# A change to a kernel

A Trainium2 kernel in raw Bass. Each change is traced through the code before it is run; then its result is given, and at the end why.

## The inputs

From the reference program:

~~~python
D_MODEL = 1024
BATCH = 1
SEQ = 1024
DEPTH = 1
CHUNK = 64
PLE_DIM = 256
HEAD_DIM = 64
SWA_HEADS = 8
SWA_KV_HEADS = 2
SWA_GROUP = SWA_HEADS // SWA_KV_HEADS
WINDOW = 128
SWA_BLOCK = WINDOW
FOX_HEADS = 8
FOX_BLOCK = 128
D_FF = 4 * D_MODEL
N_BRANCH = 2
RMS_EPS = 1e-6
SWA_Q = SWA_HEADS * HEAD_DIM
SWA_KV = SWA_KV_HEADS * HEAD_DIM
FOX_W = FOX_HEADS * HEAD_DIM
GATE_W = N_BRANCH * D_MODEL
SPLIT_POINTS = tuple(np.cumsum([SWA_Q, SWA_KV, SWA_KV, FOX_W, FOX_W, FOX_W, FOX_HEADS]).tolist())
D_IN = SPLIT_POINTS[-1] + GATE_W
N_MIXERS = 2
N_POOL_LAYERS = (DEPTH + N_MIXERS - 1) // N_MIXERS
N_GLA_LAYERS = DEPTH // N_MIXERS
POOL_WIDTH = D_MODEL
POOL_WINDOWS = (2, 4, 8, 16)
POOL_GROUPS = len(POOL_WINDOWS)
POOL_GROUP_DIM = POOL_WIDTH // POOL_GROUPS
GLA_HEADS = 4
GLA_KEY_WIDTH = D_MODEL // 2
GLA_VALUE_WIDTH = D_MODEL
GLA_HEAD_K = GLA_KEY_WIDTH // GLA_HEADS
GLA_HEAD_V = GLA_VALUE_WIDTH // GLA_HEADS
GLA_GATE_RANK = 16
GLA_GATE_NORMALIZER = 16.0
def setup_inputs(seed=0):
    out = dict(first_inputs(seed))
    for name, value in second_inputs(seed + 1).items():
        if name != "x":
            out[name + "_2"] = value
    return out
def setup_inputs(seed=0):
    import zlib
    import numpy as np
    out = dict(_drawn_inputs(seed))
    spreads = {}
    factors = {'g_mix': 7.282,
     'swa_sinks': 8.0,
     'g_mlp': 3.03,
     'g_ple': 8.0,
     'norm_w_2': 4.33,
     'pool_group_b_2': 5.348,
     'final_norm_w_2': 2.831}
    for name, (base, spread) in spreads.items():
        noise = np.random.default_rng([zlib.crc32(name.encode()), seed]).standard_normal(out[name].shape)
        drawn = base * np.exp(spread * noise) if base else spread * noise
        out[name] = __import__('jax').numpy.asarray(drawn.astype(out[name].dtype))
    for name, factor in factors.items():
        out[name] = (out[name] * factor).astype(out[name].dtype)
    return out
~~~

## The kernel

This version passes the check below. Parts that the changes do not touch are left out, as marked.

~~~python
from contextlib import ExitStack
import numpy as np
import concourse.bass as bass
from concourse import mybir
F32 = mybir.dt.float32
F32R = mybir.dt.float32r
ALU = mybir.AluOpType
ACT = mybir.ActivationFunctionType
P = 128
D = 1024
NT = 8
EPS = 1e-6
FAR = 1e38
K = 1024
# ... lines 15 to 20 left out
    def of(self, *key):
        return self.sem, self.place[key]
    def up(self, *key):
        assert self.keys[self.n] == key, (self.keys[self.n], key)
        self.n += 1
        return self.sem, self.step
    def all(self):
        return self.sem, self.end
# ... lines 29 to 31 left out
    def wait_ge(self, sem, n):
        if self.met.get(id(sem), 0) < n:
            self.met[id(sem)] = n
            self.eng.wait_ge(sem, n)
def build(nc, A, out):
    ctx = ExitStack()
    with ctx:
        def new_sem(name):
            return ctx.enter_context(nc.semaphore(name))
        def signal(name, keys):
            return Signal(new_sem(name), keys)
        def follows(prior, keys):
            return Signal(prior.sem, keys, prior.step, prior.end)
        def landing(name, keys):
            return Signal(new_sem(name), keys, 16)
# ... lines 47 to 49 left out
        def at(name, off, shape, dt=F32):
            n = int(np.prod(shape[1:])) * 4
            assert off + n <= SIZE, (name, off, n)
            return nc.alloc_sbuf_tensor_at(name, list(shape), dt, offset=ARENA0 + off)
# ... lines 54 to 61 left out
        GB = at("GB", o, [P, D])
        o += 4096
        OH = o
        H = at("H", OH, [P, NT, D])
        OU = OH + 32 * K
        UH = at("UH", OU, [P, NT, D], F32R)
        UL = at("UL", OU + 32 * K, [P, NT, D], F32R)
        OX = OU + 64 * K
# ... lines 70 to 73 left out
        PS = ctx.enter_context(nc.psum_tensor("PS", [P, 8, 512], F32))
        def bank(b, n=512):
            return PS[:, b, 0:n]
# ... lines 77 to 84 left out
        out_v = out.rearrange("b (t p) d -> p (b t) d", p=P)
# ... lines 86 to 92 left out
        w_pi, w_gr, w_po = mat("pool_in_w_2"), mat("pool_group_w_2"), mat("pool_out_w_2")
# ... lines 94 to 102 left out
        qa_d, qb_d, kb_d = (scratch(n, [4, 2, P, D]) for n in ("qa", "qb", "kb"))
# ... lines 104 to 122 left out
            def at(self, k, c0, c1):
                (r, s), a = ring(self.load_of(k)), (k % self.per) * self.width
                return RH[r][:, s, a + c0:a + c1], RL[r][:, s, a + c0:a + c1]
        def slab512(w, r0, c0, nk=8):
            idx = []
            for j in range(nk // 2):
                src = w[r0 + 256 * j:r0 + 256 * j + 256, c0:c0 + 512].rearrange("(k p) c -> p k c", p=P)
                idx.append(load([(lambda s: s.rearrange("p (k c) -> p k c", k=2), src)], 1024))
            return Slab(idx, 2, 512)
# ... lines 132 to 151 left out
        S_qb = slab512(w_in, 0, 768)
        S_kb = slab512(w_in, 0, 1280)
        S_vb = slab512(w_in, 0, 1792)
        S_y = [(slab512(w_fx, 0, 512 * j, 4), slab512(w_sa, 0, 512 * j, 4)) for j in range(2)]
        S_mx = [slab512(w_mix, 0, 512 * j) for j in range(2)]
# ... lines 157 to 163 stand in the diff
        w_high, w_low = signal("w_high", [(i,) for i in range(NL)]), signal("w_low", [(i,) for i in range(NL)])
        w_used = new_sem("w_used")
        used = {}
        ts = range(NT)
        consts_in, gain_in = landing("consts_in", [("c",)]), landing("gain_in", [(n,) for n in ("mix", "mlp", "ple", "final", "out")])
        gain2_in = landing("gain2_in", [("pool",)])
        small_in = landing("small_in", [(n,) for n in ("inv", "bf", "snk", "pgb", "psc")])
        x_in = [landing(f"x_in{t}", [(n,) for n in ("norm", "mix", "h2_out", "h2_in")]) for t in ts]
        late_first = [4, 5, 6, 7, 0, 1, 2, 3]
# ... lines 173 to 179 stand in the diff
        normed = signal("normed", [(s, t) for s in orders for t in orders[s]])
        turned, u_high = signal("turned", turns), signal("u_high", turns)
        u_low = signal("u_low", [v for v in turns if v[0] != "mlp"])
        def turned_before(s, t):
# ... lines 184 to 189 left out
        XT = [at(f"XT{i}", OX + 4096 * i, [P, D]) for i in ts]
        XM = [at(f"XM{i}", 8 * K + 4096 * i, [P, D]) for i in range(2)]
        XS = [at(f"XS{i}", OX + 48 * K + 4096 * i, [P, D]) for i in range(2)]
# ... lines 193 to 196 left out
        spill_sum, spill_high, spill_low = signal("spill_sum", spills), signal("spill_high", spills), signal("spill_low", spills)
# ... lines 198 to 206 left out
        each = [(t,) for t in ts]
# ... lines 208 to 218 left out
        QS = at("QS", OH, [P, 4, D], F32R)
        BIAS = at("BIAS", OX + 48 * K, [P, 8, 256])
        T = [at(f"T{i}", OH + (16 + 4 * i) * K, [P, D]) for i in range(2)]
        PRH, PRL = (at(f"PR{n}", OH + (24 + 4 * i) * K, [P, 2, 512], F32R) for i, n in enumerate("HL"))
        OA = [at("OA0", OX + 24 * K, [P, 2, D]), at("OA1", OX + 40 * K, [P, 2, D])]
# ... lines 224 to 230 stand in the diff
        w_end = [len(w_tiles[i]) - 1 for i in wins]
        def window_events():
            found = []
            for i in wins:
                at_ = 10 + 5.55 * i + 3 * (i // NT)
# ... lines 236 to 244 left out
        SWA = window_events()
# ... lines 246 to 258 left out
        w_biased = signal("w_biased", [(i, r, x) for i, r in of_kind(SWA, "bias") for x in range(2)])
        w_topped, w_shifted, w_sunk = (signal(n, of_kind(SWA, "maximum")) for n in ("w_topped", "w_shifted", "w_sunk"))
        w_sinked = signal("w_sinked", [(i,) for i, r in of_kind(SWA, "probs") if r == 0])
        w_expd = signal("w_expd", [(i, a) for i, r in of_kind(SWA, "probs") for a in (2 * r, 2 * r + 1)])
        w_summed, w_inverted = (signal(n, of_kind(SWA, "inverse")) for n in ("w_summed", "w_inverted"))
        w_normed = signal("w_normed", of_kind(SWA, "norm"))
        w_turned, w_phigh, w_plow = (signal(n, of_kind(SWA, "turn")) for n in ("w_turned", "w_phigh", "w_plow"))
# ... lines 266 to 268 left out
        def quarter(name, off, j, k, dt=F32):
            return at(name, off, [P, 8, 1024], dt)[:, 4 * j:4 * j + 4, 512 * k:512 * k + 512]
        def block(name, off, dt=F32):
            return at(name, off, [P, 4, 512], dt)[:, :, :]
# ... lines 273 to 315 left out
        VB = at("VB", OH, [P, 8, NT, P], F32R)
# ... lines 317 to 321 left out
        PFH, PFL = (at(f"PF{n}", OU + 40 * K + 8 * K * i, [P, 4, 512], F32R) for i, n in enumerate("HL"))
# ... lines 323 to 409 left out
        by_token = [(c, t) for c in range(2) for t in ts]
        mix_sum, mix_added = signal("mix_sum", by_token), signal("mix_added", by_token)
        class Kind:
            def __init__(self, p, bank, fresh):
                self.p, self.bank, self.fresh = p, bank, fresh
# ... lines 415 to 457 left out
        wb_in = [follows(spill_out[i], [(u,) for u in units]) for i in range(4)]
        wf_sum_first = follows(f_topped, [(0, v[0]) for v in first_sums])
        wf_sum = follows(o_low_end, [(u, v[0]) for u in range(1, 8) for v in sums_of(u)])
        all_steps = [(n,) for n in range(n_steps)]
        wf_high, wf_low = follows(f_expd, all_steps), follows(f_biased, all_steps)
        WH = [block(f"WH{i}", (32 * K, 40 * K)[i], F32R) for i in range(2)]
        made = [(n,) for n in range(n_steps) if not loaded(n)]
        af_high, af_low = follows(f_high, made), follows(f_inverted, made)
# ... lines 466 to 476 left out
        hid_sum = follows(tok_sum, [(u, v) for u in range(1, 8, 2) for v in ("S1", "S3", "S2", "S4")])
# ... lines 478 to 489 left out
        st_sum = follows(f_scored, [(n, s) for n in range(n_steps) for s in range(4)])
# ... lines 491 to 495 left out
        ff_into_h = follows(y_first, into_h_keys)
# ... lines 497 to 504 left out
        quarters = [(j, hf) for j in range(2) for hf in range(2)]
# ... lines 506 to 512 left out
        YH = [at(f"YH{i}", (OH, 0)[i], [P, 4, D], F32R) for i in range(2)]
        YL = [at(f"YL{i}", (OH, 0)[i] + 16 * K, [P, 4, D], F32R) for i in range(2)]
        YF = [at(f"YF{i}", (OH, 0)[i] + 16 * K, [P, 4, D]) for i in range(2)]
        PLH, PLL = (at(f"PL{n}", 32 * K + 8 * K * i, [P, 2, D], F32R) for i, n in enumerate("HL"))
        WN = [at(f"WN{i}", OX + 48 * K + 4160 * i, [P, 1040]) for i in range(2)]
        tiles = [(g, j) for g in range(4) for j in range(2)]
        po_first = [(0, 0), (1, 0), (0, 1), (1, 1)]
# ... lines 520 to 537 stand in the diff
            return pl_added.of(*pl_keys[n]) if n < 8 else pl_added_end.of(n - 8)
        u_bank = {}
        for t in ts:
            after = (t, t + 1) if t <= 4 else ((4, 5), (6, 7), (4, 5))[t - 5]
# ... lines 542 to 547 left out
        def tensor(pe):
# ... lines 549 to 551 left out
            def take(b, *by):
                if b in bank_by:
                    on.wait_ge(*bank_by[b])
                bank_by[b] = by
            def transposes(b, blocks):
                for n, src in enumerate(blocks):
                    ins = pe.transpose(PS[:, b, P * n:P * n + P], src, ident)
# ... lines 559 to 568 left out
            def products(groups, ks, release=(), between=None):
                for k in ks:
                    for n, (o_ap, slab, operands, ready, sums, key) in enumerate(groups):
                        ld = slab.load_of(k)
                        on.wait_ge(*w_low.of(ld))
                        on.wait_ge(*ready(k))
                        (sh, sl), (mh, ml) = operands(k)
                        first, last = k == ks[0], k == ks[-1]
                        done = n == len(groups) - 1 and slab in release and (last or slab.load_of(k + 1) != ld)
                        pe.matmul(o_ap, sh, mh, start=first, stop=False)
                        pe.matmul(o_ap, sh, ml, start=False, stop=False)
                        ins = pe.matmul(o_ap, sl, mh, start=False, stop=last)
                        if last and sums is not None:
                            ins.then_inc(*sums.up(*key))
                            if done:
                                used[ld] = sums.of(*key)
                        elif done:
                            n_used[0] += 1
                            ins.then_inc(w_used, 1)
                            used[ld] = (w_used, n_used[0])
                    if between and k in between:
                        between[k]()
# ... lines 591 to 593 left out
            def by_columns(slab, j, half, b, sums, key, ready, hi=UH, lo=UL, cols=(0, 512)):
                t0, t1 = 512 * half + cols[0], 512 * half + cols[1]
# ... lines 596 to 618 left out
            for t in ts:
# ... lines 620 to 622 left out
                for k in range(8):
# ... lines 624 to 627 left out
                    w_hi, _ = S_ms.at(k, 128, 264)
                    o_both = PS[:, b, 0:272].rearrange("p (a c) -> p a c", a=2)
                    if k < 7:
                        pe.matmul(o_both, UH[:, k, tok], both, start=(k == 0), stop=False)
                        ins = pe.matmul(PS[:, b, 0:136], UL[:, k, tok], w_hi, start=False, stop=False)
# ... lines 633 to 661 left out
            def window(kind, i, r):
                g, n, last = i // NT, i % NT, w_end[i]
                if kind == "scores":
                    b, s0 = 4 + r, P * w_tiles[i][0]
# ... lines 666 to 672 stand in the diff
                                            KD[:, g, part, s0:s0 + 256], start=(part == 0), stop=(part == 1))
                    ins.then_inc(*w_scored.up(i, r))
                elif kind == "turn":
                    w = P * len(w_tiles[i])
# ... lines 677 to 680 left out
                elif kind == "values":
                    if r == 0:
                        take(7, *w_added.of(i, 1))
                    on.wait_ge(*w_plow.of(i, r))
# ... lines 685 to 691 left out
            for n in g_steps:
                fresh = g_order[n][1] not in g_goes_on
                (mh, ml), wl = g_side(n), g_form(n)[1]
                for s in range(4):
# ... lines 696 to 700 left out
                    for k in range(4):
# ... lines 702 to 704 left out
                        ins = pe.matmul(bank(s), wl[:, k, q], mh[:, k, :], start=False, stop=(k == 3), skip_group_check=True)
# ... lines 706 to 850 left out
            for g in range(4):
                su, sg, sw = S_pi[g]
# ... lines 853 to 867 left out
                else:
# ... lines 869 to 872 left out
                    for n, (j, hf) in enumerate(quarters):
                        take(4 - b0 + n, *silu_done.of(g, j, hf))
                    products([columns(sg, g, j, hf, 4 - b0 + 2 * j + hf, ps_sum) for j, hf in quarters], range(8), [sg])
                b0 = 4 * (g % 2)
                for n, (j, hf) in enumerate(quarters):
# ... lines 878 to 895 stand in the diff
            def copy(dst, src, **more):
                return act.activation(dst, src, ACT.Copy, **more)
            def split_to(last):
                while n_split[0] <= min(last, NL - 1):
                    i = n_split[0]
                    n_split[0] += 1
                    n, (r, s) = loads[i][1], ring(i)
                    on.wait_ge(*raw_in[s].of(i, len(loads[i][0]) - 1))
                    copy(RH[r][:, s, 0:n], RAW[r][:, s, 0:n]).then_inc(*w_high.up(i))
            def square(s, t, junk, src):
                act.activation(junk, src, ACT.Square, accum_out=ssq[:, t:t + 1]).then_inc(*squared.up(s, t))
# ... lines 907 to 1210 left out
            def pooled(g, j):
# ... lines 1212 to 1214 left out
                if (g, j) != (0, 0):
                    on.wait_ge(*po_low.of(*tiles[2 * g + j - 1]))
                copy(WN[0][:, 16:1040], PS[:, b:b + 2, :].rearrange("p b c -> p (b c)")).then_inc(*po_copied.up(g, j))
                on.wait_ge(*po_main.of(g, j))
                on.wait_ge(*po_fixed.of(g, j))
                if g:
                    on.wait_ge(*pr_sum.of(g - 1, 1, 1))
                copy(PLH[:, j, :], WN[g % 2][:, 16:1040]).then_inc(*po_high.up(g, j))
            def silu(g, j, hf):
                tile = 2 * g + j
                on.wait_ge(*ps_sum.of(g, j, hf))
                for t in ts:
                    on.wait_ge(*x_in[t].of("h2_out"))
# ... lines 1228 to 1237 stand in the diff
            split_to(S_pi[0][1].idx[1])
            u_hi("pool", 7)
            for g in range(4):
                su, sg, sw = S_pi[g]
                if g == 0:
# ... lines 1243 to 1265 stand in the diff
            def less(dst, src, high):
                return dve.tensor_tensor(dst, src, high.bitcast(F32), ALU.subtract)
            def split_to(last):
                while n_split[0] <= min(last, NL - 1):
                    i = n_split[0]
                    n_split[0] += 1
                    n, (r, s) = loads[i][1], ring(i)
                    on.wait_ge(*w_high.of(i))
                    less(RL[r][:, s, 0:n], RAW[r][:, s, 0:n], RH[r][:, s, 0:n]).then_inc(*w_low.up(i))
            def scaled(t, dst, src, gain):
                return dve.scalar_tensor_tensor(out=dst, in0=src, scalar=rst[:, t:t + 1], in1=gain, op0=ALU.mult, op1=ALU.mult)
# ... lines 1277 to 1281 left out
            def norm(s, t, gain=GB):
                on.wait_ge(*rooted.of(s, t))
                if s == "mix":
                    on.wait_ge(*gain_in.of("mix"))
                    dst = XT[t]
                else:
                    on.wait_ge(*(gain2_in.of("pool") if s == "pool" else gain_in.of(s)))
                    on.wait_ge(*turned_before(s, t))
                    dst = (XM if s == "mlp" else XS)[t % 2]
# ... lines 1291 to 1561 left out
            def into_h(c, t, b, sums, dst, added, *key):
                d = slice(512 * c, 512 * c + 512)
                on.wait_ge(*sums)
                dve.tensor_tensor(dst[:, t, d], bank(b), dst[:, t, d], ALU.add).then_inc(*added.up(*key))
# ... lines 1566 to 1652 left out
            dve.tensor_tensor(UB[0, 0], UB[0, 1], UB[0, 0], ALU.subtract).then_inc(*tok_sum.up("T1"))
            on.wait_ge(*tok_sum.of("T1"))
            dve.tensor_tensor(T2F, UB[1, 1], UB[0, 0], ALU.subtract).then_inc(*tok_sum.up("T2"))
# ... lines 1656 to 1660 left out
            dve.tensor_tensor(UB[1, 0], T2F, UB[1, 0], ALU.subtract).then_inc(*tok_sum.up("T4"))
            dve.tensor_tensor(UB[0, 1], UB[1, 1], UB[0, 1], ALU.subtract).then_inc(*tok_sum.up("T3"))
# ... lines 1663 to 1788 left out
            def pooled(g, j):
# ... lines 1790 to 1792 left out
                for n in range(g + 1):
                    src, dst, s = WN[n % 2], WN[(n + 1) % 2], 1 << n
                    if s in (1, 4):
                        on.wait_ge(*ready)
                        dve.tensor_tensor(dst[:, 16:1040], src[:, 16:1040], src[:, 16 - s:1040 - s], ALU.add).then_inc(
                            *shift_dve.up(g, j, s))
                    ready = (shift_dve if s in (1, 4) else shift_pool).of(g, j, s)
                src, dst = WN[(g + 1) % 2], WN[g % 2]
                on.wait_ge(*ready)
                dve.scalar_tensor_tensor(out=dst[:, 32:1040], in0=src[:, 32:1040], scalar=1.0 / w, in1=u[:, 16:1024], op0=ALU.mult,
                                         op1=ALU.subtract).then_inc(*po_main.up(g, j))
                on.wait_ge(*small_in.all())
                dve.tensor_tensor(dst[:, 16:32], src[:, 16:32], INV[:, g, :], ALU.mult).then_inc(*po_edge.up(g, j))
                on.wait_ge(*po_edge.of(g, j))
# ... lines 1807 to 1812 stand in the diff
            u_lo("pool", 6)
            split_to(S_pi[0][1].idx[1])
            u_lo("pool", 7)
            for g in range(4):
                su, sg, sw = S_pi[g]
                if g == 0:
                    split_to(sg.idx[-1] + 4)
                    on.wait_ge(*turned.of("pool", 7, 1))
                    for n in range(2):
# ... lines 1822 to 1827 stand in the diff
                    split_to(sg.idx[-1] + 4)
                for j, hf in quarters:
                    tile = 2 * g + j
                    z = YF[tile // 4][:, tile % 4, 512 * hf:512 * hf + 512]
# ... lines 1832 to 1865 stand in the diff
                on.wait_ge(*squared.of(s, t))
                pool.tensor_scalar(rms[:, t:t + 1], ssq[:, t:t + 1], 1.0 / D, EPS, ALU.mult, ALU.add).then_inc(*meaned.up(s, t))
                on.wait_ge(*meaned.of(s, t))
                on.wait_ge(*half_set.of())
# ... lines 1870 to 1922 left out
            for n, (name, dst, a, b, op) in enumerate(first_sums):
# ... lines 1924 to 1932 left out
                pool.tensor_tensor(WF[place[dst]], WF[place[a]], WF[place[b]], op).then_inc(*wf_sum_first.up(0, name))
# ... lines 1934 to 1937 left out
            for t in late_first:
                on.wait_ge(*pl_gated.of(0, t))
                pool.tensor_tensor(H[:, t, 0:512], H[:, t, 0:512], SG[t % 4][:, :], ALU.add).then_inc(*pl_added.up(0, t))
            for s, t in squares[24:40]:
                root(s, t)
            for g, j in tiles:
                for n in (1, 3):
                    if n <= g:
                        src, dst, s = WN[n % 2], WN[(n + 1) % 2], 1 << n
# ... lines 1947 to 1953 stand in the diff
            def fetch(first, last=None):
                for i in range(first, first + 1 if last is None else last + 1):
                    r, s = ring(i)
                    if before_in_slot(i) is not None:
                        on.wait_ge(*used[before_in_slot(i)])
                    for n, (view, src) in enumerate(loads[i][0]):
                        sp.dma_start(view(RAW[r][:, s, :]), src).then_inc(*raw_in[s].up(i, n))
            def fetch_after(slab):
                end = (NL if slab.idx[0] >= N1 else N1) - 1
                fetch(slab.idx[0] + NRING, min(slab.idx[-1] + NRING, end))
            def x_to_h(t, what):
                sp.dma_start(H[:, t, :], x_v[:, t, :]).then_inc(*x_in[t].up(what))
            def gain(name, key):
                sp.dma_start(GB[:, :], row(name)).then_inc(*gain_in.up(key))
            def spill(v):
# ... lines 1969 to 1971 left out
                dst = spill_to[name][0][j, :, :, 512 * h:512 * h + 512].rearrange("a p c -> p a c")
# ... lines 1973 to 1976 left out
            def stack(dst, src, j, r, sig, *keys):
                own = slice(64 * r, 64 * r + 64)
                for part in range(2):
                    sp.dma_start(dst[64 * part:64 * part + 64, :].bitcast(F32), src[j, part, own, :]).then_inc(*sig.up(*keys[part]))
# ... lines 1981 to 1997 left out
            def store_block(name):
                on.wait_ge(*u_low.of("mix", 7, 1))
                for m, v in enumerate(u_quarter(*u_blocks[name])):
                    sp.dma_start(ug_d[name][m].rearrange("p (k c) -> p k c", k=4), v.bitcast(F32)).then_inc(*ug_out.up(name, m))
            def store_turned(name):
                on.wait_ge(*t_low.of(name))
                for m, v in enumerate((TH, TUL[:, t_place[name], :, :])):
                    sp.dma_start(ug_d[name][m].rearrange("p (k c) -> p k c", k=4), v.bitcast(F32)).then_inc(*t_out.up(name, m))
            def gate_block(u, name):
                i, j = int(name[1]) - 1, int(name[2]) - 1
                c = 2312 + D * u + 512 * i
                src = w_in[512 * j:512 * j + 512, c:c + 512]
                sp.dma_start(g_spot[0][g_place[u][name]], src.rearrange("(k p) c -> p k c", p=P)).then_inc(*gw_in[name].up(u))
# ... lines 2011 to 2017 stand in the diff
            store_block("B11")
            for v in spills[4:8]:
                spill(v)
            store_block("B12")
# ... lines 2022 to 2056 left out
            for n in g_steps:
                u, p = g_order[n]
                for s in range(4):
# ... lines 2060 to 2069 left out
                    if s == 1 and n == 13:
                        load_again("B21")
                    if (n, s) == (0, 1):
                        for v in spill_out:
                            on.wait_ge(*v.all())
# ... lines 2075 to 2081 stand in the diff
                if n == 9:
                    fetch(S_vb.idx[0], S_vb.idx[1])
                elif n == 12:
                    fetch(S_vb.idx[2], S_vb.idx[3])
# ... lines 2086 to 2088 left out
            def rows_free():
                on.wait_ge(*used[S_vb.idx[1]])
# ... lines 2091 to 2229 left out
            sp.dma_start(PST[:, :, :], p_v).then_inc(*p_in.up())
            def store_h2(t):
                on.wait_ge(*h2_normed.of(t))
                sp.dma_start(h2_d[:, t, :], H[:, t, :]).then_inc(*x_in[t].up("h2_out"))
            on.wait_ge(*st_sum.of(55, 3))
            sp.dma_start(GB2[:, :], row("norm_w_2")).then_inc(*gain2_in.up("pool"))
            on.wait_ge(*normed.of("ple", 3))
            gain("g_final", "final")
            fetch_after(S_pl[0][0])
            fetch_after(S_pl[0][1])
            for t in range(6):
                store_h2(t)
            fetch_after(S_pl[1][0])
# ... lines 2243 to 2261 stand in the diff
        @block.tensor
        def _(eng):
            tensor(eng)
        @block.scalar
        def _(eng):
            scalar(eng)
        @block.vector
        def _(eng):
            vector(eng)
        @block.gpsimd
        def _(eng):
            gpsimd(eng)
        @block.sync
        def _(eng):
# ... lines 2276 to 2295 left out
def kernel(**inputs):
# ... lines 2297 to 2307 left out
    for key, a in arrays.items():
        args[key[3:]] = nc.dram_tensor(key, a.shape, mybir.dt.from_np(a.dtype), kind="ExternalInput").ap()
# ... lines 2310 to 2313 left out
~~~

## The check

Each version is built for the chip and then run in the instruction-level simulator with its race detector on. The run must end, and the outputs must be finite and agree with the reference within bounds. A version can fail by a data race, a semaphore race, a deadlock, NaN or inf, wrong values, a read of memory that it has not written, or a refusal by the build. The simulator fills memory that was never written with NaN and refuses most reads of bytes that still belong to an earlier tile. The race detector takes semaphore waits and drains, with what follows from them, as order. Queue order serves between TensorE's matmuls and transposes, except in the row-tile case below; on another engine it does not order a compute instruction's write after an earlier compute instruction's read, whatever the distance. It also counts as data races, when nothing orders them, two engines on one PSUM bank and 32-partition quadrant, reads included; two matmuls from different row tiles of one tiling mode into one bank and quadrant; and two Pool instructions in which different Q7 cores both read or both write the same 16 partitions, the cores being counted from each operand's start partition. A wait on an engine's compute instruction covers its earlier compute instructions. Most reads of SBUF or PSUM bytes last written under another tensor's name are refused, padding included.

## Change 1, to the kernel above

~~~diff
--- before.py
+++ after.py
@@ -157,7 +157,6 @@
         N1 = len(loads)
         S_pl = [(slab512(w_pg, 0, 512 * c), slab512(w_pp, 0, 512 * c, 2)) for c in range(2)]
         S_pi = [(slab256(w_pi, 0, 256 * g), slab256(w_pi, 0, D + 256 * g), slab256(w_gr, 256 * g, 0, 2)) for g in range(4)]
-        S_po = [slab512(w_po, 0, 512 * j) for j in range(2)]
         NL = len(loads)
         raw_in = [landing(f"raw_in{s}", [(i, n) for i in range(NL) if ring(i)[1] == s for n in range(len(loads[i][0]))])
                   for s in range(NRING)]
@@ -173,7 +172,7 @@
         orders = {"mix": ts, "mlp": ts, "ple": late_first, "pool": ts}
         squares = [(s, t) for s in ("mix", "mlp", "ple") for t in orders[s]]
         squares += [("final", 0)] + [v for t in range(1, NT) for v in (("final", t), ("pool", t - 1))] + [("pool", 7)]
-        squares += [("out", t) for t in ts]
+        squares += [("out", t) for t in late_first]
         squared, meaned, rooted = signal("squared", squares), signal("meaned", squares), signal("rooted", squares)
         half_set = signal("half_set", [()])
         turns = [(s, t, q) for s in orders for t in orders[s] for q in range(2)]
@@ -224,7 +223,7 @@
         TMP = [at(f"TMP{i}", OGB + 2048 * i, [P, 512]) for i in range(2)]
         GST = [at(f"GST{i}", OX + 32 * K + 2048 * i, [P, 512]) for i in range(4)]
         mx, nm, es, den = (F[:, 16 * i:16 * i + 16] for i in range(4))
-        qs_in = [landing(f"qs_in{g}", [(a, n) for a in range(4) for n in range(2)]) for g in range(2)]
+        qs_in = [[landing(f"qs_in{g}{r}", [(a, n) for a in (2 * r, 2 * r + 1) for n in range(2)]) for r in range(2)] for g in range(2)]
         bias_in = landing("bias_in", [()])
         wins = range(2 * NT)
         w_tiles = [((i % NT - 1, i % NT) if i % NT else (0,)) for i in wins]
@@ -520,18 +519,47 @@
         pu_sum = signal("pu_sum", [(0, j, hf) for j, hf in po_first] + [(g, *v) for g in range(1, 4) for v in quarters])
         ps_sum = signal("ps_sum", [(0, 0, 0), (0, 1, 0), (0, 0, 1), (0, 1, 1)] + [(g, *v) for g in range(1, 4) for v in quarters])
         parts = [(g, *v) for g in range(4) for v in quarters]
-        pr_sum, silu_open, silu_done, mixed_done, y_high, y_low = (
-            follows(v, parts) for v in (spill_sum, spill_high, spill_low, w_biased, w_expd, w_plow))
+        pr_sum, silu_open, silu_done = (follows(v, parts) for v in (spill_sum, spill_high, spill_low))
+        last_parts = [(3, j, hf) for hf in range(2) for j in range(2)]
+        mixed_done = follows(w_biased, parts[:12] + last_parts)
+        y_high, y_low = (follows(v, [(g, j) for g in range(2) for j in range(2)]) for v in (w_expd, w_plow))
         po_copied, po_main, po_edge, po_fixed, po_high, po_low = (
             follows(v, tiles) for v in (w_sinked, w_topped, w_summed, w_inverted, w_phigh, w_added))
         shift_dve = signal("shift_dve", [(g, j, s) for g, j in tiles for s in (1, 4) if s < 2 << g])
         shift_pool = signal("shift_pool", [(g, j, s) for g, j in tiles for s in (2, 8) if s < 2 << g])
         pads_set = signal("pads_set", [(0,), (1,)])
         H2 = at("H2", OU, [P, NT, D])
-        RES = [at(f"RES{i}", OU + 32 * K + 4096 * i, [P, D]) for i in range(4)]
-        po_sum, out_added = signal("po_sum", by_token), signal("out_added", by_token)
-        res_normed = signal("res_normed", each)
-        res_out = [landing(f"res_out{i}", [(t,) for t in ts if t % 4 == i]) for i in range(4)]
+        po_kinds = [Kind(1, 0, True), Kind(2, 4, True), Kind(4, 4, True), Kind(6, 0, False), Kind(7, 0, False), Kind(5, 4, True),
+                    Kind(3, 4, False)]
+        o_steps = range(7)
+        po_sum = follows(st_sum, [(n, s) for n in o_steps for s in range(4)])
+        out_added = follows(ff_into_h, [(n, s, x) for n in (1, 0, 2, 3, 4, 5, 6) for s in range(4) for x in range(2 if n == 4 else 1)])
+        def out_freed(n, s):
+            return out_added.of(n, s, 1 if n == 4 else 0)
+        def halved(name, off, half, dt=F32):
+            return at(name, off, [P, 4, D], dt)[:, :, 512 * half:512 * half + 512]
+        OB11, OB12 = halved("OB11", OH, 1), halved("OB12", 0, 0)
+        OB21, OT2, OB22 = (block(n, OU + (32 + 8 * i) * K) for i, n in enumerate(("OB21", "OT2", "OB22")))
+        o_wide = [OB11, OB21, OB21, OT2, OB12, OB11, OB22]
+        OWH = [block(f"OWH{i}", OX + 12 * K * i, F32R) for i in range(2)]
+        o_wide_lo = [block("OWL0", OX + 24 * K, F32R), block("OWL1", OX + 36 * K, F32R), block("OWL2", OU + 32 * K, F32R),
+                     block("OWL3", OU + 40 * K, F32R), halved("OWL4", 0, 0, F32R), halved("OWL5", OH, 1, F32R),
+                     block("OWL6", OU + 48 * K, F32R)]
+        po_in = {n: follows(wb_in[i], [()]) for i, n in enumerate(("B11", "B12", "B21", "B22"))}
+        pw_sum = follows(wf_sum, [("T1",), ("T2",), ("T4",), ("T3",)])
+        pw_high, pw_low = (follows(v, [(n,) for n in o_steps]) for v in (wf_high, wf_low))
+        OA11, OA21, OA12, OA22 = (halved(n, off + 16 * K, i % 2) for i, (n, off) in enumerate(
+            (("OA11", OH), ("OA21", OH), ("OA12", 0), ("OA22", 0))))
+        o_tok = [OA11, OA12, OA22, OA22, OA21, OA11, OA12]
+        OTH = [halved("OTH0", OH, 0, F32R), block("OTH1", OU + 56 * K, F32R), block("OTH2", 32 * K, F32R)]
+        o_tok_lo = [halved("OTL0", 0, 1, F32R), block("OTL1", OX + 48 * K, F32R), block("OTL2", 40 * K, F32R),
+                    halved("OTL3", 0, 1, F32R), halved("OTL4", OH + 16 * K, 1, F32R), halved("OTL5", OH + 16 * K, 0, F32R),
+                    halved("OTL6", 16 * K, 0, F32R)]
+        pt_sum = follows(hid_sum, [(v,) for v in ("S3", "S2", "S1", "S4")])
+        pt_high, pt_low = (follows(v, [(n,) for n in o_steps[1:]]) for v in (af_high, af_low))
+        JK = [at(f"JK{i}", OX + 36 * K + 4096 * i, [P, D]) for i in range(2)]
+        res_normed = signal("res_normed", [(t,) for t in late_first])
+        res_out = [landing(f"res_out{i}", [(t,) for t in late_first if t % 4 == i]) for i in range(4)]
         def both_of(v, e):
             return v.rearrange("p (j r c) -> p j r c", j=2, r=2)[:, :, e, :]
         def pl_free(n):
@@ -666,7 +694,7 @@
                     take(b, *w_biased.of(i, r, 1))
                     on.wait_ge(*kd_low.all())
                     on.wait_ge(*kd_high.all())
-                    on.wait_ge(*qs_in[g].all())
+                    on.wait_ge(*qs_in[g][r].all())
                     for x in range(2):
                         for part in range(2):
                             ins = pe.matmul(PS[:, b, 256 * x:256 * x + 256], QS[:, 2 * r + x, P * n:P * n + P],
@@ -878,18 +906,20 @@
                     take(b0 + n, *mixed_done.of(g, j, hf))
                 products([by_columns(sw, j, hf, b0 + n, pr_sum, (g, j, hf), lambda k: po_low.of(g, k), PLH, PLL)
                           for n, (j, hf) in enumerate(quarters)], range(2), [sw])
-            def way_out(c, t):
-                d = slice(P * t, P * t + P)
-                return (bank(t), S_po[c], lambda k: ((YH[k // 4][:, k % 4, d], YL[k // 4][:, k % 4, d]), S_po[c].at(k, 0, 512)),
-                        lambda k: y_low.of(k // 2, k % 2, t // 4), po_sum, (c, t))
-            for c in range(2):
-                for t0 in (0, 4):
-                    for t in range(t0, t0 + 4):
-                        take(t, *out_added.of(c, t))
-                        if c:
-                            products([way_out(c, t)], range(8), [S_po[c]] if t == 7 else ())
-                    if not c:
-                        products([way_out(c, t) for t in range(t0, t0 + 4)], range(8), [S_po[c]] if t0 else ())
+            for n in o_steps:
+                kind = po_kinds[n]
+                for s in range(4):
+                    b, q = kind.bank + s, slice(P * s, P * s + P)
+                    take(b, *out_freed(n, s))
+                    on.wait_ge(*pw_low.of(n))
+                    on.wait_ge(*(pt_low.of(n) if n else y_low.of(1, 1)))
+                    for k in range(4):
+                        sh, sl = OTH[n % 3][:, k, q], o_tok_lo[n][:, k, q]
+                        mh, ml = OWH[n % 2][:, k, :], o_wide_lo[n][:, k, :]
+                        pe.matmul(bank(b), sh, mh, start=(k == 0 and kind.fresh), stop=False, skip_group_check=True)
+                        pe.matmul(bank(b), sh, ml, start=False, stop=False, skip_group_check=True)
+                        ins = pe.matmul(bank(b), sl, mh, start=False, stop=(k == 3), skip_group_check=True)
+                    ins.then_inc(*po_sum.up(n, s))
         def scalar(act):
             on = Waits(act)
             n_split = [0]
@@ -1228,10 +1258,31 @@
                 on.wait_ge(*normed.of("pool", 7))
                 act.activation(YF[tile // 4][:, tile % 4, 512 * hf:512 * hf + 512], bank(4 - 4 * (g % 2) + 2 * j + hf),
                                ACT.Sigmoid).then_inc(*silu_open.up(g, j, hf))
-            def mixed(g, j, hf):
-                tile, d = 2 * g + j, slice(512 * hf, 512 * hf + 512)
-                on.wait_ge(*mixed_done.of(g, j, hf))
-                copy(YH[tile // 4][:, tile % 4, d], YF[tile // 4][:, tile % 4, d]).then_inc(*y_high.up(g, j, hf))
+            def mixed(g, j):
+                tile = 2 * g + j
+                on.wait_ge(*mixed_done.of(g, j, 0))
+                copy(OTH[0][:, tile, :], OA11[:, tile, :]).then_inc(*y_high.up(g, j))
+            def out_wide_high(n):
+                if n == 0:
+                    on.wait_ge(*po_in["B11"].of())
+                    on.wait_ge(*used[S_pi[2][2].idx[0]])
+                    on.wait_ge(*used[S_pi[3][0].idx[0]])
+                elif n == 1:
+                    on.wait_ge(*po_in["B21"].of())
+                    on.wait_ge(*used[S_pi[3][1].idx[0]])
+                    on.wait_ge(*used[S_pi[3][1].idx[1]])
+                else:
+                    on.wait_ge(*(po_in["B22"].of() if n == 6 else pw_sum.of({2: "T4", 3: "T2", 4: "T3", 5: "T1"}[n])))
+                    on.wait_ge(*po_sum.of(n - 2, 3))
+                copy(OWH[n % 2], o_wide[n]).then_inc(*pw_high.up(n))
+            def out_tok_high(n):
+                if n < 3:
+                    on.wait_ge(*mixed_done.of(3, 1, n - 1))
+                    on.wait_ge(*ps_sum.of(3, 1, 1))
+                else:
+                    on.wait_ge(*pt_sum.of({3: "S2", 4: "S3", 5: "S1", 6: "S4"}[n]))
+                    on.wait_ge(*po_sum.of(n - 3, 3))
+                copy(OTH[n % 3], o_tok[n]).then_inc(*pt_high.up(n))
             split_to(S_pi[0][1].idx[0])
             u_hi("pool", 5)
             u_hi("pool", 6)
@@ -1243,23 +1294,31 @@
                     split_to(sg.idx[-1] + 4)
                 else:
                     split_to(su.idx[-1] + 4)
+                if g == 3:
+                    out_wide_high(0)
                 for j in range(2):
                     pooled(g, j)
                 if 0 < g < 3:
                     split_to(sg.idx[-1] + 4)
                 for j, hf in quarters:
                     silu(g, j, hf)
-                split_to(sw.idx[-1] + 4 if g < 3 else sg.idx[-1] + 4)
-                for j, hf in quarters:
-                    mixed(g, j, hf)
-            split_to(NL - 1)
-            for t in ts:
-                on.wait_ge(*out_added.of(1, t))
-                if t >= 4:
-                    on.wait_ge(*res_out[t % 4].of(t - 4))
-                else:
-                    on.wait_ge(*ps_sum.of(3, 1, 1))
-                square("out", t, RES[t % 4][:, :], H2[:, t, :])
+                if g < 3:
+                    split_to(sw.idx[-1] + 4)
+                if g < 2:
+                    for j in range(2):
+                        mixed(g, j)
+            out_wide_high(1)
+            out_tok_high(1)
+            out_tok_high(2)
+            for n in range(2, 7):
+                out_wide_high(n)
+                if n < 6:
+                    out_tok_high(n + 1)
+            for i, t in enumerate(late_first):
+                on.wait_ge(*(out_added.of(5, t - 4, 0) if t >= 4 else out_added.of(6, t, 0)))
+                if i >= 2:
+                    on.wait_ge(*squared.of("out", late_first[i - 2]))
+                square("out", t, JK[t % 2][:, :], H2[:, t, :])
         def vector(dve):
             on = Waits(dve)
             n_split = [0]
@@ -1807,6 +1866,30 @@
                 dve.tensor_tensor(dst[:, 16:32], dst[:, 16:32], u[:, 0:16], ALU.subtract).then_inc(*po_fixed.up(g, j))
                 on.wait_ge(*po_high.of(g, j))
                 less(PLL[:, j, :], dst[:, 16:1040], PLH[:, j, :]).then_inc(*po_low.up(g, j))
+            def out_wide_low(n):
+                on.wait_ge(*pw_high.of(n))
+                if n == 4:
+                    on.wait_ge(*pw_sum.of("T3"))
+                less(o_wide_lo[n], o_wide[n], OWH[n % 2]).then_inc(*pw_low.up(n))
+            def out_wide_sum(name):
+                if name == "T1":
+                    on.wait_ge(*po_in["B12"].of())
+                    on.wait_ge(*pw_low.of(0))
+                    ins = dve.tensor_tensor(OB11, OB12, OB11, ALU.subtract)
+                elif name == "T3":
+                    on.wait_ge(*po_in["B22"].of())
+                    on.wait_ge(*pw_sum.of("T1"))
+                    ins = dve.tensor_tensor(OB12, OB22, OB12, ALU.subtract)
+                elif name == "T2":
+                    on.wait_ge(*ps_sum.of(3, 1, 1))
+                    on.wait_ge(*po_in["B22"].of())
+                    on.wait_ge(*pw_sum.of("T1"))
+                    ins = dve.tensor_tensor(OT2, OB22, OB11, ALU.subtract)
+                else:
+                    on.wait_ge(*pw_low.of(1))
+                    on.wait_ge(*pw_sum.of("T2"))
+                    ins = dve.tensor_tensor(OB21, OT2, OB21, ALU.subtract)
+                ins.then_inc(*pw_sum.up(name))
             split_to(S_pi[0][1].idx[0])
             u_lo("pool", 5)
             norm("pool", 7, GB2)
@@ -1822,6 +1905,11 @@
                         dve.memset(WN[n][:, 0:16], 0.0).then_inc(*pads_set.up(n))
                 else:
                     split_to(su.idx[-1] + 4)
+                if g == 3:
+                    on.wait_ge(*mixed_done.of(1, 1, 1))
+                    dve.tensor_tensor(OA21, OA11, OA21, ALU.subtract).then_inc(*pt_sum.up("S3"))
+                    out_wide_low(0)
+                    out_wide_sum("T1")
                 for j in range(2):
                     pooled(g, j)
                 if 0 < g < 3:
@@ -1832,34 +1920,96 @@
                     on.wait_ge(*silu_open.of(g, j, hf))
                     dve.scalar_tensor_tensor(out=z, in0=bank(4 - 4 * (g % 2) + 2 * j + hf), scalar=psc[:, tile:tile + 1], in1=z,
                                              op0=ALU.mult, op1=ALU.mult).then_inc(*silu_done.up(g, j, hf))
-                split_to(sw.idx[-1] + 4 if g < 3 else sg.idx[-1] + 4)
-                for j, hf in quarters:
+                if g < 3:
+                    split_to(sw.idx[-1] + 4)
+                for _, j, hf in parts[4 * g:4 * g + 4] if g < 3 else last_parts:
                     tile, d = 2 * g + j, slice(512 * hf, 512 * hf + 512)
-                    q, i = tile // 4, tile % 4
-                    y = YF[q][:, i, d]
+                    y = YF[tile // 4][:, tile % 4, d]
                     on.wait_ge(*pr_sum.of(g, j, hf))
                     on.wait_ge(*silu_done.of(g, j, hf))
                     dve.scalar_tensor_tensor(out=y, in0=bank(4 * (g % 2) + 2 * j + hf), scalar=pgb[:, tile:tile + 1], in1=y,
                                              op0=ALU.add, op1=ALU.mult).then_inc(*mixed_done.up(g, j, hf))
-                    on.wait_ge(*y_high.of(g, j, hf))
-                    less(YL[q][:, i, d], y, YH[q][:, i, d]).then_inc(*y_low.up(g, j, hf))
+                    if g < 2 and hf == 0:
+                        on.wait_ge(*y_high.of(g, j))
+                        less(o_tok_lo[0][:, tile, :], y, OTH[0][:, tile, :]).then_inc(*y_low.up(g, j))
+            def out_tok_low(n):
+                on.wait_ge(*pt_high.of(n))
+                if n == 1:
+                    on.wait_ge(*po_low.of(3, 1))
+                elif n == 2:
+                    on.wait_ge(*pr_sum.of(3, 1, 1))
+                elif n == 3:
+                    on.wait_ge(*po_sum.of(0, 3))
+                elif n == 4:
+                    on.wait_ge(*pt_sum.of("S2"))
+                elif n == 6:
+                    on.wait_ge(*pt_sum.of("S4"))
+                less(o_tok_lo[n], o_tok[n], OTH[n % 3]).then_inc(*pt_low.up(n))
+            def out_tok_sum(name):
+                if name == "S2":
+                    on.wait_ge(*pt_low.of(2))
+                    ins = dve.tensor_tensor(OA22, OA22, OA21, ALU.subtract)
+                elif name == "S1":
+                    on.wait_ge(*y_low.of(1, 1))
+                    on.wait_ge(*pt_sum.of("S2"))
+                    ins = dve.tensor_tensor(OA11, OA22, OA11, ALU.add)
+                else:
+                    on.wait_ge(*pt_low.of(1))
+                    on.wait_ge(*pt_sum.of("S2"))
+                    ins = dve.tensor_tensor(OA12, OA12, OA22, ALU.subtract)
+                ins.then_inc(*pt_sum.up(name))
+            def out_sum(n, s):
+                t = 4 + s if n in (2, 4, 5) else s
+                on.wait_ge(*po_sum.of(n, s))
+                on.wait_ge(*x_in[t].of("h2_in"))
+                for x in range(2 if n == 4 else 1):
+                    q = x if n == 4 else (0, 0, 0, 1, 0, 1, 1)[n]
+                    prior = {0: (1, 0), 4: (2, 0), 5: (4, 1), 6: (3, 0)}.get(n)
+                    if prior is not None and (n, x) != (4, 1):
+                        on.wait_ge(*out_added.of(prior[0], s, prior[1]))
+                    h = H2[:, t, 512 * q:512 * q + 512]
+                    dve.tensor_tensor(h, h, bank(po_kinds[n].bank + s), ALU.subtract if n == 2 else ALU.add).then_inc(
+                        *out_added.up(n, s, x))
+            def out_sums(n):
+                for s in range(4):
+                    out_sum(n, s)
             def out_step(t):
                 on.wait_ge(*rooted.of("out", t))
                 on.wait_ge(*gain_in.of("out"))
-                scaled(t, RES[t % 4][:, :], H2[:, t, :], GB[:, :]).then_inc(*res_normed.up(t))
-            split_to(S_pi[3][2].idx[-1] + 4)
-            for t in ts:
-                if t == 4:
-                    split_to(NL - 3)
-                on.wait_ge(*x_in[t].of("h2_in"))
-                into_h(0, t, t, po_sum.of(0, t), H2, out_added, 0, t)
-            split_to(NL - 1)
-            for t in ts:
-                on.wait_ge(*out_added.of(0, t))
-                into_h(1, t, t, po_sum.of(1, t), H2, out_added, 1, t)
-                if t:
-                    out_step(t - 1)
+                scaled(t, H2[:, t, :], H2[:, t, :], GB[:, :]).then_inc(*res_normed.up(t))
+            out_wide_low(1)
+            out_tok_low(1)
+            out_tok_low(2)
+            out_wide_sum("T2")
+            out_wide_sum("T4")
+            out_tok_sum("S2")
+            out_wide_low(2)
+            out_sums(1)
+            out_sums(0)
+            out_tok_low(3)
+            out_wide_low(3)
+            out_wide_sum("T3")
+            out_tok_low(4)
+            out_sums(2)
+            out_tok_sum("S1")
+            out_wide_low(4)
+            out_tok_low(5)
+            out_tok_sum("S4")
+            out_sums(3)
+            out_wide_low(5)
+            out_tok_low(6)
+            out_sums(4)
+            out_wide_low(6)
+            out_sum(5, 0)
+            for s in range(1, 4):
+                out_sum(5, s)
+                out_step(3 + s)
+            out_sum(6, 0)
             out_step(7)
+            for s in range(1, 4):
+                out_sum(6, s)
+                out_step(s - 1)
+            out_step(3)
         def gpsimd(pool):
             on = Waits(pool)
             def root(s, t):
@@ -1947,7 +2097,7 @@
                         on.wait_ge(*shift_dve.of(g, j, s // 2))
                         pool.tensor_tensor(dst[:, 16:1040], src[:, 16:1040], src[:, 16 - s:1040 - s], ALU.add).then_inc(
                             *shift_pool.up(g, j, s))
-            for t in ts:
+            for t in late_first:
                 root("out", t)
         def sync(sp):
             on = Waits(sp)
@@ -2011,7 +2161,9 @@
             def queries(g):
                 for a in range(4):
                     spilled("qa", 2 * g + a // 2)
-                    stack(QS[:, a, :], qa_d, 2 * g + a // 2, a % 2, qs_in[g], (a, 0), (a, 1))
+                    if g:
+                        on.wait_ge(*w_biased.of(NT - 1, a // 2, 1))
+                    stack(QS[:, a, :], qa_d, 2 * g + a // 2, a % 2, qs_in[g][a // 2], (a, 0), (a, 1))
             for v in spills[0:4]:
                 spill(v)
             fetch_after(S_qa)
@@ -2075,7 +2227,6 @@
                         sp.dma_start(BIAS[:, :, :], A["c_bias"]).then_inc(*bias_in.up())
                     for step in (8 * n + 2 * s, 8 * n + 2 * s + 1):
                         if ("queries", NT - 1, 0) in swa_steps[step]:
-                            on.wait_ge(*w_biased.of(NT - 1, 1, 1))
                             queries(1)
                     on.wait_ge(*gate_copied.of(n, s))
                     sp.dma_start(gates_d[u, p - 1, s, :, :], GST[s][:, :]).then_inc(*gate_out[s].up(n, s))
@@ -2243,19 +2394,27 @@
             fetch_after(S_pl[1][1])
             store_h2(6)
             store_h2(7)
-            for g in range(4):
+            def out_block(name, dst):
+                i, j = 512 * int(name[1]) - 512, 512 * int(name[2]) - 512
+                sp.dma_start(dst, w_po[i:i + 512, j:j + 512].rearrange("(k p) c -> p k c", p=P)).then_inc(*po_in[name].up())
+            for g in range(3):
                 for slab in S_pi[g]:
                     fetch_after(slab)
-            on.wait_ge(*normed.of("pool", 7))
+                if g == 1:
+                    for t in ts:
+                        on.wait_ge(*x_in[t].of("h2_out"))
+                    on.wait_ge(*normed.of("pool", 7))
+                    out_block("B11", OB11)
+                    out_block("B12", OB12)
             gain("final_norm_w_2", "out")
             on.wait_ge(*ps_sum.of(3, 1, 1))
+            out_block("B21", OB21)
+            out_block("B22", OB22)
             for t in ts:
-                on.wait_ge(*x_in[t].of("h2_out"))
                 sp.dma_start(H2[:, t, :], h2_d[:, t, :]).then_inc(*x_in[t].up("h2_in"))
-            fetch_after(S_po[0])
-            for t in ts:
+            for t in late_first:
                 on.wait_ge(*res_normed.of(t))
-                sp.dma_start(out_v[:, t, :], RES[t % 4][:, :]).then_inc(*res_out[t % 4].up(t))
+                sp.dma_start(out_v[:, t, :], H2[:, t, :]).then_inc(*res_out[t % 4].up(t))
             for s in res_out:
                 on.wait_ge(*s.all())
         block = ctx.enter_context(nc.Block())
~~~

### Trace

1. Hunks in order.
   - `S_po` goes, so NL falls.
   - The `out` squares move to `late_first`.
   - `qs_in` is split per g and r.
   - The declarations rename semaphores through `follows` and add the blocks OB*, OT2, OWH, OWL*, OA*, OTH, OTL* and JK.
   - The window scores wait on `qs_in[g][r]`.
   - TensorE gets seven block products in banks 0-7.
   - ScalarE gets `mixed(g, j)`, `out_wide_high`, `out_tok_high` and squares into JK.
   - VectorE gets the low parts, the block sums, `out_sum`, and `out_step` in place in H2.
   - Pool roots `late_first`.
   - The queries wait per a, and sync loads four blocks of `w_po` and stores H2.

2. Algebra.
   - On the token side, S3 = A11-A21 goes to OA21. OA22 = A22-S3 = S2, OA11 = S2+A11 = S1, and OA12 = A12-S2 = S4.
   - On the weight side, T1 = B12-B11, T3 = B22-B12, T2 = B22-T1 and T4 = T2-B21.
   - Products n=0..6 are A11·B11, A12·B21, A22·T4, S2·T2, S3·T3, S1·T1 and S4·B22.
   - H11 gets n1+n0, and H21 gets -n2+(n0+n3+n4). H12 gets (n0+n3)+(n5+n6), and H22 gets (n0+n3+n4)+n5. These are the four right sums, and the signs in `out_sum` match.

3. PSUM.
   - n=0 starts fresh in banks 0-3, and n=3 and n=4 add there. n=1, 2 and 5 start fresh in banks 4-7, and n=6 adds to n=5.
   - Could `start` lose a partial sum? The Trainium skill's page on PSUM says a first matmul clears bits for the whole bank. Each bank holds one group of 512 columns, so nothing else is hit.
   - n=3 takes bank 0 after `out_added` of (0,0,0), and n=2 takes bank 4 after (1,0,0). n=4 takes bank 0 after (3,0,0), and n=6 takes bank 4 after (5,0,0).
   - For g=3, b0=4. Banks 0-3 are released by `silu_done` and banks 4-7 by `mixed_done`. Bank order closes.

4. Signal orders.
   - `out_added` keys run n = 1,0,2,3,4,5,6, and VectorE issues exactly that. n=4 gives (s,0),(s,1) for each s.
   - `pw_sum` is T1,T2,T4,T3 in both places, and `pt_sum` is S3,S2,S1,S4 in both.
   - `pw_high` is issued as 0, 1, 2..6 and `pt_high` as 1, 2, 3..6.
   - `y_high` and `y_low` get (0,0),(0,1),(1,0),(1,1).
   - `last_parts` for g=3 gives (0,0),(1,0),(0,1),(1,1), which the loop repeats.
   - Which engine last raised each inherited semaphore is partly in left-out lines.

5. Weight blocks.
   - OB11 is OH, half 1, and OTH0 is OH, half 0. OB12 is offset 0, half 0, and OTL0 is offset 0, half 1. All are disjoint.
   - The DMA writes under the names OB11, OB12, OB21 and OB22, and every first read of those names follows `po_in`.
   - T1 overwrites OB11 after `pw_low.of(0)`. T4 overwrites OB21 after `pw_low.of(1)`. OT2 is written before it is read.
   - OWL2..OWL6 lie in place over sources that their own subtraction reads. The overwrite of T1 by OWL5 comes after T2 is complete, since `pw_sum` T2 is waited by T4 earlier on the queue.

6. Slots of the token side.
   - OTH1 (OU+56K) and OB21 (OU+32K) replace UL after `ps_sum.of(3, 1, 1)`.
   - OTH2 and OTL2 replace PLH and PLL after `pr_sum` of (3,1,1), directly or through `mixed_done`.
   - OTL1 replaces WN0 after `po_low.of(3, 1)`. OTL3 replaces OTL0 after `po_sum.of(0, 3)`.
   - JK overlies OWL1, but its first write follows `out_added` of (5,0,0), long after n=1.
   - OWH slots are rewritten after `po_sum.of(n - 2, 3)`.
   - These orders close.

7. Who writes the OA blocks?
   - The definition is `halved(n, off + 16 * K, i % 2)`, and `halved` calls `at(name, off, [P, 4, D], dt)`. That makes four new tensors named OA11, OA21, OA12 and OA22.
   - OA11 starts at OH+16K, the address of YF0: `YF = [at(f"YF{i}", (OH, 0)[i] + 16 * K, ...)`. OA12 starts at 16K, the address of YF1.
   - For tile 0, hf 0, the sigmoid writes `YF[tile // 4][:, tile % 4, ...]` under YF0. VectorE's `z` multiply writes `YF[tile // 4]` too. The `mixed_done` operation writes `y = YF[tile // 4][:, tile % 4, d]`, again YF0.
   - No instruction writes OA11 before `copy(OTH[0][:, tile, :], OA11[:, tile, :])`.

8. Does any line close that?
   - `mixed(0, 0)` waits on `mixed_done.of(0, 0, 0)`. The order is right and the bytes hold the right numbers, but their last writer used the name YF0.
   - A semaphore does not change the owner.
   - The four bytes per element and the dtype agree, but `at` gives a separate allocation and not a slice of YF.
   - The low part `less(o_tok_lo[0][:, tile, :], y, ...)` reads YF0, its proper name, so only the OA reads are affected.

9. The same reads later.
   - S3 is `dve.tensor_tensor(OA21, OA11, OA21, ...)` at g=3. It reads both halves under OA names while the last writes came through YF0.
   - `out_tok_high(1)` reads OA12 and `out_tok_high(2)` reads OA22, both last written as YF1.
   - After S3, OA21 has its own writer, but the other three do not before their first read.

10. Progress up to there.
    - For g=3, `split_to(su.idx[-1] + 4)` covers sg and sw, two loads and one.
    - `out_wide_high(0)` waits for `used` of the g=2 group slab and of the g=3 input slab. They need splits already issued, `po_low` of g=2 and `silu_done` of g=2.
    - No cycle shows, and step 8's read comes at g=0 before any of this.

11. Queries.
    - For g=1, slot a waits on `w_biased.of(NT - 1, a // 2, 1)`, which follows the scores of the same r.
    - The scores read only slots 2r and 2r+1, each covered by `qs_in[g][r]`.
    - Whether the r=1 scores can be reached early is covered by their own wait.

12. Weighing.
    - The algebra, bank order, signal order and slot reuse hold on the printed lines.
    - The read of OA11 in `mixed(0, 0)` meets bytes owned by YF0 on every schedule, and it comes before all the new products.
    - The forecast is a refused read of another tensor's bytes. The remaining doubt is whether the aliases count as separate owners, or whether a hidden inherited semaphore trips earlier.

Verdict before the run: it reads memory that it has not written, or goes out of bounds (chance of passing: 34 in 100).

### Result

The version read memory that it had not written, or went out of bounds.

~~~text
RuntimeError: Attempt to read data for sbuf tensor OA11_226 (id: 184) accessed memory that's potentially conflicting with
  - YF0_205 (line 53, 
~~~

## Trying a fix

Steps 7 and 8 found it: the message's OA11_226 is the separate tensor made by `halved`, and YF0_205 is the owner that the pooling code wrote. Step 9's reads of OA21, OA12 and OA22 have the same fault, so all four must become slices of YF.

~~~diff
--- before.py
+++ after.py
@@ -549,6 +549,5 @@
         pw_sum = follows(wf_sum, [("T1",), ("T2",), ("T4",), ("T3",)])
         pw_high, pw_low = (follows(v, [(n,) for n in o_steps]) for v in (wf_high, wf_low))
-        OA11, OA21, OA12, OA22 = (halved(n, off + 16 * K, i % 2) for i, (n, off) in enumerate(
-            (("OA11", OH), ("OA21", OH), ("OA12", 0), ("OA22", 0))))
+        OA11, OA21, OA12, OA22 = (YF[i // 2][:, :, 512 * (i % 2):512 * (i % 2) + 512] for i in range(4))
         o_tok = [OA11, OA12, OA22, OA22, OA21, OA11, OA12]
         OTH = [halved("OTH0", OH, 0, F32R), block("OTH1", OU + 56 * K, F32R), block("OTH2", 32 * K, F32R)]
~~~

The slices keep addresses, shapes and halves, and reads in `mixed`, S3 and `out_tok_high` now use the tensor that wrote the bytes. Later low parts OTL4, OTL5 and OTL6 are read under their own names after being written, so they bring no like refusal. No space is added. What remains is a hidden second fault, in the inherited semaphores or in slots whose earlier users stand in left-out lines. Chance of passing: 68 in 100.

The patched version passed the check.

The passing run bears out the cause: with the four names as slices of YF, the refusal is gone, and no second fault shows. The patched version was not run on a chip. Addresses, halves, operations and waits stay as they were, so the patch only quiets the check. No overlap or part of the change is given up. "must become slices of YF" is too strong: the reads themselves could index YF.

## Why change 1 failed

The deciding rule is in the check's statement: most reads of bytes last written under another tensor's name are refused. A wait gives order, not ownership. Before the change, `mixed` copied from `YF[tile // 4]`, the very tensor that the pooling code had written, so reader and writer shared one name. On the printed code a chip would read the intended bytes after the wait, so only the checker objects.

The trace in hindsight. The verdict of the trace was right, and by the real cause. Steps 7 and 8 decided it.

Step 6 is incomplete: OTL1 has 8192 bytes and WN1 starts 4160 bytes in, so it also covers 4032 bytes of WN1. The same `po_low.of(3, 1)` covers that.

Steps 4 and 10 rested partly on left-out lines about inherited semaphores and slab loads. The patched version keeps those lines and passes, so neither hid a fault that the check sees. Step 12's doubt about aliases is settled by the first run: they count as separate owners.

To carry over. When a change adds names for bytes that existing code already writes, find the last writer's tensor name for each first read. This check refuses most reads through a new allocation at the same address until the bytes read have been written under the new name, even where the semaphores order the read after the old write. A read through a slice of the writer's tensor is accepted.
